# A change to a kernel

A Trainium2 kernel in Tile. Each change is traced through the code before it is run; then its result is given, and at the end why.

## The inputs

From the reference program:

~~~python
D_MODEL = 1024
BATCH = 1
SEQ = 1024
DEPTH = 2
CTX_LEN = 256
GRID_W = 64
N_MIXERS = 2
N_ATTN_LAYERS = (DEPTH + 1) // 2
N_SSD_LAYERS = DEPTH // 2
EPS = 1e-6
ATTN_HEAD_DIM = 64
ATTN_HEADS = D_MODEL // ATTN_HEAD_DIM
ATTN_KV_HEADS = 4
ATTN_GROUP = ATTN_HEADS // ATTN_KV_HEADS
ATTN_WIDTH = ATTN_HEADS * ATTN_HEAD_DIM
ATTN_KV_WIDTH = ATTN_KV_HEADS * ATTN_HEAD_DIM
ATTN_IN = 2 * ATTN_WIDTH + 2 * ATTN_KV_WIDTH
WINDOW = 128
BLOCK = 128
ROPE_BASE = 10000.0
SSD_WIDTH = 2 * D_MODEL
SSD_HEAD_DIM = 64
SSD_HEADS = SSD_WIDTH // SSD_HEAD_DIM
SSD_GROUPS = 8
SSD_HEADS_PER_GROUP = SSD_HEADS // SSD_GROUPS
SSD_STATE = 128
SSD_CONV = 5
SSD_CHUNK = 128
SSD_CONV_DIM = SSD_WIDTH + 2 * SSD_GROUPS * SSD_STATE
SSD_IN = SSD_WIDTH + SSD_CONV_DIM + 2 * SSD_HEADS
kernel_name = "hybrid_swa_ssd_diffusion_prefix"
_drawn_inputs = setup_inputs
def setup_inputs(seed: int = 0) -> dict:
    key = jax.random.key(seed)
    ks = jax.random.split(key, 20)
    f32 = jnp.float32
    nrm = lambda k, shape, s: jax.random.normal(k, shape, f32) * s
    dt0 = jnp.exp(jax.random.uniform(ks[12], (N_SSD_LAYERS, 2, SSD_HEADS), f32,
                                     math.log(1e-3), math.log(1e-1)))
    return {
        'x': nrm(ks[0], (BATCH, SEQ, D_MODEL), 1.0),
        'c': nrm(ks[1], (BATCH, D_MODEL), 1.0),
        'ctx': nrm(ks[2], (BATCH, CTX_LEN, D_MODEL), 1.0),
        'c_ctx': nrm(ks[3], (D_MODEL,), 1.0),
        'w_ada': nrm(ks[4], (DEPTH, D_MODEL, 3 * D_MODEL), 0.5 * D_MODEL ** -0.5),
        'b_ada': nrm(ks[5], (DEPTH, 3 * D_MODEL), 0.02),
        'attn_w_in': nrm(ks[6], (N_ATTN_LAYERS, D_MODEL, ATTN_IN), D_MODEL ** -0.5),
        'attn_sink': nrm(ks[7], (N_ATTN_LAYERS, ATTN_HEADS), 0.5),
        'attn_w_out': nrm(ks[8], (N_ATTN_LAYERS, ATTN_WIDTH, D_MODEL), ATTN_WIDTH ** -0.5),
        'ssd_w_in': nrm(ks[9], (N_SSD_LAYERS, D_MODEL, SSD_IN), D_MODEL ** -0.5),
        'ssd_conv_w': nrm(ks[10], (N_SSD_LAYERS, SSD_CONV, SSD_CONV_DIM), SSD_CONV ** -0.5),
        'ssd_conv_b': nrm(ks[11], (N_SSD_LAYERS, SSD_CONV_DIM), 0.02),
        'ssd_dt_bias': dt0 + jnp.log(-jnp.expm1(-dt0)),
        'ssd_a_log': jnp.log(jax.random.uniform(ks[13], (N_SSD_LAYERS, 2, SSD_HEADS), f32, 1.0, 16.0)),
        'ssd_d': 1.0 + nrm(ks[14], (N_SSD_LAYERS, SSD_HEADS), 0.1),
        'ssd_norm_w': 1.0 + nrm(ks[15], (N_SSD_LAYERS, SSD_WIDTH), 0.1),
        'ssd_w_out': nrm(ks[16], (N_SSD_LAYERS, SSD_WIDTH, D_MODEL), SSD_WIDTH ** -0.5),
        'final_norm_w': 1.0 + nrm(ks[17], (D_MODEL,), 0.1),
    }
def setup_inputs(seed=0):
    import zlib
    import numpy as np
    out = dict(_drawn_inputs(seed))
    spreads = {}
    factors = {'ctx': 3.868, 'attn_sink': 8.0, 'ssd_conv_b': 6.717, 'ssd_d': 4.949}
    for name, (base, spread) in spreads.items():
        noise = np.random.default_rng([zlib.crc32(name.encode()), seed]).standard_normal(out[name].shape)
        drawn = base * np.exp(spread * noise) if base else spread * noise
        out[name] = __import__('jax').numpy.asarray(drawn.astype(out[name].dtype))
    for name, factor in factors.items():
        out[name] = (out[name] * factor).astype(out[name].dtype)
    return out
~~~

## The kernel

This version passes the check below. Parts that the changes do not touch are left out, as marked.

~~~python
from collections import deque
from contextlib import ExitStack
import concourse.bass as bass
import concourse.tile as tile
from concourse import mybir
from concourse._compat import with_exitstack
from concourse.masks import make_identity
F32 = mybir.dt.float32
BF16 = mybir.dt.bfloat16
F32R = mybir.dt.float32r
AF = mybir.ActivationFunctionType
ALU = mybir.AluOpType
PSUM = bass.MemoryType.PSUM
DRAM = bass.MemoryType.DRAM
P = 128
D = 1024
KT = D // P
LAT = 1024
CTX = 256
# ... lines 20 to 22 left out
TT = [(0, 512), (512, 512), (1024, 256)]
# ... lines 24 to 28 left out
R = 4
HP = 64
NST = 128
NCH = LAT // P
NCC = CTX // P
SW = 2048
BUFS = dict(
    wr=2, wh=2, wl=2, arow=1, rr512=2, sqt=3, ut=3, ar=3, ah=2, al=2,
    pj=1, S=2, pt=2, pv=1,
    rope_b=2, qf=3, qh=3, ql=2, kHH=2, kLL=2, qs=2, sgt=2, sm=7, mx=2, nm=2, es=2, sums=2, ph=2, pl=2, co=1, ot=2,
    oraw=3, h1=2, h1k=8, wada=6, gq=1, sqa=1,
    cacc=2, cctx=1, bT=2, cT=2, xn4=4, xn2=1, bn4=4, bn2=1, sz=2, xw=2, hf=2, hx=2, M=2, bw=2, y2=1, xs=1, uT=2, pj2=2, psX=3, sk=2, dg=2,
)
G0 = 4
AHEAD = 1
PACE = 4
PARTS = 8
SLACK = (0, 0, 0)
QC = 5
TAILP = (3, 7)
N512, N256 = 0.229, 0.120
FRONT = 4 * 48 * N512 + 3 * 24 * N256 + 8 * 24 * N256
# ... lines 51 to 56 stand in the diff
    def __init__(self):
        self.q, self.late, self.now, self.lag = deque(), deque(), 0.0, 0.0
    def extend(self, steps):
        self.q.extend(steps)
    append = lambda self, step: self.q.append(step)
    def pop(self):
        if not self.q:
            self.late.popleft()[1]()
            return
        f = self.q.popleft()
        if isinstance(f, tuple):
            self.late.extend((self.now + f[0], x) for x in f[1])
        else:
            f()
    def run(self, cost):
# ... lines 72 to 76 left out
        while self.late and self.late[0][0] <= self.now:
            self.late.popleft()[1]()
    def drain(self, n):
        while n and (self.q or self.late):
# ... lines 81 to 84 left out
class Kernel:
    def __init__(self, ctx, tc, a, dump=None):
        self.ctx, self.tc, self.nc, self.a = ctx, tc, tc.nc, a
        self.dump = dump or {}
        self.n = 0
    def pool(self, name, bufs=1, space=None, ctx=None, side=None):
        kw = {} if side is None else {"side": side}
        if space is not None:
            kw["space"] = space
        if space != DRAM:
            kw["reuse_waits"] = "tile"
        return (ctx or self.ctx).enter_context(self.tc.tile_pool(name=name, bufs=bufs, **kw))
    def t(self, pool, shape, dt, tag, bufs=None):
        self.n += 1
        kw = {"bufs": bufs or BUFS.get(tag, 1)}
        return pool.tile(shape, dt, tag=tag, name=f"{tag}_{self.n}", **kw)
    def build(self):
        nc, a = self.nc, self.a
        t = self.t
        self.cp = self.pool("const")
        self.up = self.pool("u")
        self.dr = self.pool("dram", space=DRAM)
        cp = self.cp
        self.ident = t(cp, [P, P], F32, "ident")
# ... lines 109 to 129 left out
    def load_cond(self, p):
        nc, t, cp = self.nc, self.t, self.cp
# ... lines 132 to 134 left out
        nc.scalar.activation(th, cc, AF.Tanh, scale=0.5)
# ... lines 136 to 142 left out
    def adaln_col(self, layer, n, pool, ps):
        nc, t = self.nc, self.t
        st = {}
        def step(k):
            if k == 0:
                st["ps"] = t(ps, [P, 512], F32, "aps", 2)
            raw = t(pool, [P, 4, P], F32, ("wh", "wl")[k // 4])
# ... lines 150 to 153 left out
                    nc.tensor.matmul(st["ps"][32 * j : 32 * j + 32], self.cs[:, k - 3 + j, :], st[k - 3 + j].rearrange("p a c -> p (a c)"), start=k == 3, stop=k == KT - 1)
        def fin():
            row = t(self.pq, [P, 512], F32, "qf")
# ... lines 157 to 171 left out
    def split_w(self, raw, shape, eng=None, pool=None):
# ... lines 173 to 177 left out
        (eng or nc.vector).tensor_tensor(l, raw, h, op=ALU.subtract)
        return h, l
    def load_w(self, src, kt=KT, cols=P, eng=None, pool=None):
        raw = self.t(self.wp, [P, kt, cols], F32, "wr")
        self.nc.sync.dma_start(raw, src.rearrange("p (k c) -> p k c", k=kt))
        return self.split_w(raw, [P, kt, cols], eng, pool)
    def mm3(self, ps, pairs, first=True, last=True):
# ... lines 185 to 189 left out
    def proj(self, pspool, w, i, tag="pj", m=P):
        return self.proj_h(pspool, [w], self.uH, self.uL, i, tag, m)
    def load_halves(self, src, eng=None):
# ... lines 193 to 195 left out
        for _ in self.proj_g(out, pspool, ws, rH, rL, i, tag, m):
# ... lines 197 to 201 left out
        ps = self.t(pspool, [P, 1024 if tag == "S" else 512], F32, tag)
# ... lines 203 to 208 left out
    def rstd(self, pool, pspool, sq, n, width):
        nc = self.nc
        ps = self.t(pspool, [P, 512], F32, "pj")
        nc.tensor.matmul(ps[:, :n], self.ones, sq, start=True, stop=True)
        r = self.t(pool, [P, n], F32, "sqa")
        nc.scalar.activation(r, ps[:, :n], AF.Sqrt, bias=self.eps, scale=1.0 / width)
        nc.vector.reciprocal(r, r)
        return r
    def sumsq(self, pool, parts, n):
        nc = self.nc
        acc = self.t(pool, [P, n], F32, "sqa")
# ... lines 220 to 228 left out
        self.uH[i] = self.t(self.up, [P, KT, TT[i][1]], F32R, f"uH{i}")
        self.uL[i] = self.t(self.up, [P, KT, TT[i][1]], F32R, f"uL{i}")
# ... lines 231 to 237 left out
        nc.scalar.activation(h, h, AF.Identity, bias=sh, scale=sc)
# ... lines 239 to 243 left out
    def layer0(self):
# ... lines 245 to 247 left out
        self.psA = self.pool("psA", space=PSUM, ctx=cps)
        NB = (LAT + CTX) // P
        self.uH, self.uL = [None] * 3, [None] * 3
# ... lines 251 to 255 left out
        self.wp = self.pool("wq", ctx=cw)
        p = self.pq = self.pool("qp", ctx=cw)
        c0 = ExitStack()
# ... lines 259 to 281 left out
    def rstd_c(self, pool, acc, n, width, size=512, rout=None, dout=None):
        nc, t, ps = self.nc, self.t, self.psA
        pn = t(ps, [P, 512], F32, self.ptag)
        for b in range(n // P):
            nc.tensor.matmul(pn[:, b : b + 1], acc[:, b * P : (b + 1) * P], self.ones[:, 0:1], start=True, stop=True)
        return self.rstd_n(pool, pn, n, width, size, rout, dout)
    def rstd_n(self, pool, pn, n, width, size=512, rout=None, dout=None):
        nc, t, ps = self.nc, self.t, self.psA
        nb = n // P
        rc = t(pool, [P, 4], F32, "rc", 2)[:, :nb]
        nc.scalar.activation(rc, pn[:, :nb], AF.Identity, bias=self.eps, scale=1.0 / width)
        nc.gpsimd.tensor_tensor(rc, rc, self.half.broadcast_to([P, nb]), op=ALU.pow)
        dg = t(*(dout or (pool, [P, 512], F32, "sqt"))).rearrange("p (b n) -> p b n", b=4)[:, :nb]
        nc.vector.tensor_tensor(dg, self.ident.unsqueeze(1).broadcast_to([P, nb, P]), rc.unsqueeze(2).broadcast_to([P, nb, P]), op=ALU.mult)
# ... lines 296 to 300 left out
    def ada0(self, n, raw, ps):
        nc, t = self.nc, self.t
        pj = t(ps, [P, 512], F32, "aps", 2)
# ... lines 304 to 306 left out
        row = t(self.p0, [P, 512], F32, "arow")
# ... lines 308 to 310 left out
    def norm0(self, c0, p, wvp):
        nc, t, a = self.nc, self.t, self.a
        ps = self.psA
# ... lines 314 to 316 left out
        def load_x(i):
            u = self.up
            src = self.xin(i).rearrange("(k p) n -> p k n", p=P)
# ... lines 320 to 332 left out
        def load_nat(i):
            nat[i] = []
            for b in range(TT[i][1] // P):
                x = t(p1, [P, 2, 512], F32, "wada").rearrange("p a n -> p (a n)")
                src = a["xN"][512 + b * P : 512 + (b + 1) * P] if i == 1 else a["ctxN"][b * P : (b + 1) * P]
# ... lines 338 to 353 left out
        acc = t(p1, [P, 512], F32, "sqa")
        nc.scalar.activation(acc, hs[0][0], AF.Square)
        for k in range(1, KT):
            sq = t(p1, [P, 512], F32, "sqt")
# ... lines 358 to 362 left out
        pj = [t(ps, [P, 512], F32, "pj") for _ in range(G0)]
# ... lines 364 to 390 left out
        with last():
# ... lines 392 to 394 left out
            for q in range(4):
                raw = t(p1, [P, 2, 256], F32, "wvr", 3)
# ... lines 397 to 422 left out
        nc.vector.stream_shuffle(b, ps, mask=[(j + 16) % 32 for j in range(32)])
# ... lines 424 to 431 left out
    def qk(self, p, pj, i, l=None):
# ... lines 433 to 453 left out
    def g_out(self, p, pj, x, i, tag="qf"):
# ... lines 455 to 464 left out
    def qkvg(self, p, wk, wv, wvp):
        nc, t, a = self.nc, self.t, self.a
        ps = self.psA
# ... lines 468 to 473 left out
        def kproj(x, i):
            s, n = TT[i]
            h, _ = self.qk(p, self.proj_h(ps, wk[x], self.uH, self.uL, i), i, self.kL[x][:, s : s + n])
# ... lines 477 to 518 left out
        ps = self.psA
# ... lines 520 to 558 left out
    def att_back(self, p, st, oH, oL, tick):
        nc, t = self.nc, self.t
        ps = self.psA
        j, b, i, o, kb, sms, sg, rs = st
        pv = t(ps, [P, 512], F32, "pv")
        for x, bb in enumerate(kb):
            pt = t(ps, [P, R, P], F32, "pt")
# ... lines 566 to 576 left out
        pt = t(ps, [P, 512], F32, "pt")
        for e in range(2):
            nc.tensor.transpose(pt[:, e * P : (e + 1) * P], rs[:, e].rearrange("p x d -> p (x d)"), self.ident)
        nc.vector.tensor_mul(sg, sg, pt[:, : 2 * P].rearrange("p (a n) -> p a n", a=2))
        co = t(p, [HD, 512], F32, "co")
        nc.scalar.copy(co, pv[HD:, :])
# ... lines 583 to 585 left out
        nc.gpsimd.tensor_tensor(ot, ot, sg, op=ALU.mult)
        oh = oH[i][:, 2 * j : 2 * j + 2, o : o + P]
        nc.scalar.copy(oh, ot)
        nc.gpsimd.tensor_tensor(oL[i][:, 2 * j : 2 * j + 2, o : o + P], ot, oh, op=ALU.subtract)
    def attention(self, c0, ckv):
        nc, t, a = self.nc, self.t, self.a
        ps = self.psA
        p = self.pool("att", ctx=c0)
        BUFS.update(wr=2, wh=3, wl=3, sqt=2)
        self.wp = self.pool("wo", ctx=c0)
        cq = ExitStack()
        pq = self.pool("qp1", ctx=cq)
# ... lines 598 to 603 left out
        def qg1(src, out, x):
            w = self.load_halves(a[src][x], nc.gpsimd)
            yield
            pj = []
            yield from self.proj_g(pj, ps, w, self.uH, self.uL, 1, parts=PARTS)
            out(pq, pj[0], x, 1)
        def out_steps(i):
            s, n = TT[i]
            c = 0 if i < 2 else 1
            st = {}
            def one(m):
                p = self.po
                w = self.load_halves(a["wo"][m], nc.gpsimd)
                yield
                h1 = t(self.o1, [P, n], F32, "h1k") if i == 1 else t(p, [P, n], F32, "h1")
                if i == 1:
                    st[m] = h1
                nc.sync.dma_start(h1, self.xin(i)[m * P : (m + 1) * P, :])
                out = []
                yield from self.proj_g(out, ps, w, oH, oL, i, "S" if i == 1 and m % 3 else "pj", parts=1 if i == 1 else PARTS)
                pj = out[0]
                nc.vector.scalar_tensor_tensor(h1, in0=pj[:, :n], scalar=self.mod[0][:, 16 + m, c : c + 1], in1=h1, op0=ALU.mult, op1=ALU.add)
                nc.sync.dma_start(self.h_d[m][i], h1)
                if m == 0:
                    st["acc"] = t(p, [P, n], F32, "sqa")
                    nc.scalar.activation(st["acc"], h1, AF.Square)
# ... lines 630 to 640 stand in the diff
                        h = st[k]
                    else:
                        h = t(p, [P, n], F32, "h1")
                        nc.sync.dma_start(h, self.h_d[k][i])
                    self.modulate(1, h, r, i, k)
            return [lambda m=m: one(m) for m in range(KT)] + [fin]
        pr = [lambda x=x: qg1("wq", self.q_out, x) for x in range(8)] + [lambda x=x: qg1("wg", self.g_out, x) for x in range(8)]
        fill = {2: pr[:QC], 0: pr[QC:], 1: out_steps(2) + out_steps(0)}
        total = {2: QC * PARTS, 0: (16 - QC) * PARTS, 1: 16 * PARTS + 2}
# ... lines 650 to 655 left out
        def tick(flush=False):
            nonlocal cur, nxt
            seen[i] += 1
            while done[i] < (total[i] if flush else min(total[i], -(-total[i] * seen[i] // count[i]))):
                with self.tc.high_priority(offset=-300), self.tc.issue_after(self.last[max(-len(self.last), -PACE)]):
                    if cur is None:
                        cur = nxt or fill[i].pop(0)()
                        if nxt is None:
# ... lines 664 to 672 left out
        for x, (i, j, b) in enumerate(units):
            if oH[i] is None:
                if i == 1:
# ... lines 676 to 679 left out
                    self.po = self.pool("op", ctx=c0)
                n = TT[i][1]
                oH[i] = t(self.up, [P, KT, n], F32R, f"uH{i}")
                oL[i] = t(self.up, [P, KT, n], F32R, f"uL{i}")
            if x + AHEAD < len(units):
                pend.append(self.att_front(p, x + AHEAD, *units[x + AHEAD]))
            self.att_back(p, pend.pop(0), oH, oL, tick)
        tick(True)
        ckv.close()
        self.cf = ExitStack()
        self.pf = self.pool("front", ctx=self.cf, side="right")
        self.cdt = ExitStack()
# ... lines 692 to 700 stand in the diff
                self.dump_split("u1", self.uH[i], self.uL[i], i, n, s)
    def layer1(self, c0):
        with ExitStack() as c1:
            self.ssd(c1)
    def ssd_consts(self, p):
        nc, t, a = self.nc, self.t, self.a
        ps = self.psA
        NT = NCH + NCC
        dr = self.dr
# ... lines 710 to 717 left out
        self.dsk = t(p, [P, 32], F32, "dsk")
        nc.sync.dma_start(self.dsk, a["ssd_d"].broadcast_to([P, 32]))
        self.vf = t(p, [P, NCH, 32], F32, "vf")
        self.vd = t(p, [P, NCH, 32], F32, "vd")
        self.eacs = t(p, [P, NCH, 64], F32, "eacs")
        self.dtdec = t(p, [P, NT, 64], F32, "dtdec")
        self.dtb = t(p, [P, NCH, 32], F32, "dtb")
        self.eal = t(p, [P, 64, NT], F32, "eal")
        self.acs_d = t(dr, [64, LAT], F32, "acs")
# ... lines 727 to 812 stand in the diff
        def tap(j):
            a, b = max(lo, 2 - j), min(hi, n + 2 - j)
            nc.vector.scalar_tensor_tensor(acc[:, a:b], in0=raw[:, a + j - 2 : b + j - 2], scalar=self.cw[:, x, j : j + 1], in1=acc[:, a:b], op0=ALU.mult, op1=ALU.add)
        return steps + [lambda j=j: tap(j) for j in (0, 1, 3, 4)]
    def silu(self, raw, acc):
        nc = self.nc
        return [lambda: nc.scalar.activation(raw, acc, AF.Tanh),
                lambda: nc.vector.scalar_tensor_tensor(acc, in0=raw, scalar=1.0, in1=acc, op0=ALU.add, op1=ALU.mult)]
    def front(self, g, st, post, first=None):
        nc, t, a = self.nc, self.t, self.a
        ps, p, pf = self.psA, self.ps_, self.pf
        uH, uL = self.uH, self.uL
        def weights(src, kt, cols):
            w = {}
            raw = t(self.wp, [P, kt, cols], F32, "wr")
            nc.sync.dma_start(raw, src.rearrange("p (k c) -> p k c", k=kt))
            def high():
                w["h"] = t(self.wp, [P, kt, cols], F32R, "wh")
                nc.scalar.copy(w["h"], raw)
            def low():
                w["l"] = t(self.wp, [P, kt, cols], F32R, "wl")
                nc.vector.tensor_sub(w["l"], raw, w["h"])
            w["steps"] = [high, low]
            return w
        def need(w):
            while "l" not in w:
                post.pop()
        def wx(x):
            return lambda: weights(a["w_x"][x], KT, P)
        def wz(q):
            return lambda: weights(a["w_z"][g, q], 4, 256)
        def natural(raw, acc, dst, o, n):
            steps = []
            def tr(lo, hi):
                for x in range(lo, hi):
                    nc.tensor.transpose(raw[:, x * P : (x + 1) * P], acc[:, x * P : (x + 1) * P], self.ident)
            def ev(d, lo, hi):
                nc.scalar.copy(d[:, :, o : o + P], raw[:, lo * P : hi * P].rearrange("p (c n) -> p c n", n=P))
            for d, lo, hi in dst:
                steps.append(lambda lo=lo, hi=hi: tr(lo, hi))
                steps.append(lambda d=d, lo=lo, hi=hi: ev(d, lo, hi))
            return [(LATE, steps)]
        tiles = [(16 + g, "bT"), (2 * g, 0), (2 * g + 1, 1), (24 + g, "cT")]
        st["xn"] = [t(p, [P, 4, R * HP], F32, "xn4") for _ in range(2)] + [t(p, [P, NCC, R * HP], F32, "xn2")]
        st["bn"] = [t(p, [P, 4, NST], F32, "bn4") for _ in range(2)] + [t(p, [P, NCC, NST], F32, "bn2")]
        st["sz"] = []
        loads = [wx(x) for x, _ in tiles] + [wz(0), wz(1)]
        w = first or loads[0]()
        if first is None:
            post.extend(w["steps"])
        for n, (x, kind) in enumerate(tiles):
            need(w)
            cur, w = w, loads[n + 1]()
            nat = {"bT": ("bn", 0), 0: ("xn", 0), 1: ("xn", P)}.get(kind)
            wh, wl = cur["h"], cur["l"]
            if nat:
                raw = t(ps, [P, 512], F32, "psD")[:, :CTX]
                for k in range(KT):
                    for y, (l, r) in enumerate(((wh, uH), (wh, uL), (wl, uH))):
                        nc.tensor.matmul(raw, l[:, k, :], r[2][:, k, :], start=k + y == 0, stop=k == KT - 1 and y == 2)
                        yield N256
                acc = t(pf, [P, CTX], F32, "cctx")
# ... lines 875 to 887 stand in the diff
            def done(kind=kind, acc=acc):
                st[kind] = acc
            post.append((LATE, [done]) if nat else done)
        need(w)
        w0, w = w, loads[5]()
        post.extend(w["steps"])
        for i in range(2):
            pj = t(ps, [P, 4, 256], F32, "pj2")
            for q in range(2):
                ww = (w0, w)[q]
                need(ww)
                for c in range(4):
                    for k in range(4):
                        u, v = uH[i][:, 4 * q + k, c * P : (c + 1) * P], uL[i][:, 4 * q + k, c * P : (c + 1) * P]
                        for y, (l, r) in enumerate(((u, ww["h"]), (u, ww["l"]), (v, ww["h"]))):
                            nc.tensor.matmul(pj[:, c], l, r[:, k, :], start=c % 2 + q + k + y == 0, stop=c % 2 == 1 and q == 1 and k == 3 and y == 2)
                            yield N256
                if i == 1 and q == 0 and g + 1 < G:
                    st["next"] = weights(a["w_x"][16 + g + 1], KT, P)
                    post.extend(st["next"]["steps"])
            sz = t(p, [P, 4, 256], F32, "sz")
            def tanh(sz=sz, pj=pj):
                nc.scalar.activation(sz, pj, AF.Tanh, scale=0.5)
            def prod(sz=sz, pj=pj):
                nc.vector.scalar_tensor_tensor(sz, in0=sz, scalar=1.0, in1=pj, op0=ALU.add, op1=ALU.mult)
                st["sz"] += [sz[:, x] for x in range(4)]
            post.extend([tanh, prod])
    def ssd(self, c0):
        nc, t, a = self.nc, self.t, self.a
# ... lines 917 to 923 stand in the diff
        ps2 = self.pool("scan", ctx=c0)
        ys = []
        for x in range(2):
            y = t(ps2, [P, 260], F32, f"y{x}")
            nc.vector.memset(y[:, 256:257], 16.0 * (4.0 * EPS) ** 0.5)
            ys.append(y)
        def hd(d, g):
            return slice(32 * d + 4 * g, 32 * d + 4 * g + 4)
        def X(st, c):
            return st["xn"][c // 4][:, c % 4, :]
        def B(st, c):
            return st["bn"][c // 4][:, c % 4, :]
        def xweight(st, g, c, d):
            xw = t(ps2, [P, R, HP], F32, "xw")
            nc.gpsimd.tensor_tensor(xw, X(st, c).rearrange("p (r h) -> p r h", r=R),
                                    self.dtdec[:, c, hd(d, g)].unsqueeze(2).broadcast_to([P, R, HP]), op=ALU.mult)
            return xw
        def decay(hn, h, g, c, d):
            nc.gpsimd.tensor_tensor(hn, h, self.eal[:, hd(d, g), c].unsqueeze(2).broadcast_to([P, R, HP]), op=ALU.mult)
        def flat(x):
            return x.rearrange("p r h -> p (r h)")
        def states(g, st):
            st["hb"] = {}
            jobs = [(0, 8), (0, 9), (1, 9), (1, 8)] + [(1, c) for c in range(NCH - 1, 0, -1)]
            xw = {}
            h = None
            for n, (d, c) in enumerate(jobs):
                if n == 0:
                    xw[0] = xweight(st, g, c, d)
                    yield
# ... lines 954 to 960 left out
                if n in (0, 2):
                    h = t(ps2, [P, R, HP], F32, "hx")
                    nc.scalar.copy(h, sv)
                else:
                    if n == 1:
                        hn = t(ps2, [P, R, HP], F32, "hf0")
                    else:
                        o = NCH - 1 if n == 3 else c - 1
                        hn = t(ps2, [P, R, HP], F32, f"hb{o if g % 2 == 0 else NCH - 1 - o}")
                    decay(hn, h, g, c, d)
                    nc.vector.tensor_add(hn, hn, sv)
                    if n == 1:
                        st["hf"] = hn
                    else:
                        st["hb"][o] = h = hn
                yield
# ... lines 977 to 990 left out
        def slot(n, st, fill, tick):
# ... lines 992 to 1010 left out
            y2 = t(ps2, [P, 2, R, HP], F32, "y2")
# ... lines 1012 to 1015 left out
            xs = t(ps2, [P, R, HP], F32, "xs")
            dg = t(ps2, [P, 1], F32, "dg")
            nc.vector.tensor_tensor_reduce(out=flat(xs)[:, :P], in0=pcb, in1=self.ident, scale=1.0, scalar=0.0, op0=ALU.mult, op1=ALU.add, accum_out=dg)
            sk = t(ps2, [P, R], F32, "sk")
            late = nc.vector.scalar_tensor_tensor(sk, in0=self.dtb[:, c, 4 * g : 4 * g + 4], scalar=dg, in1=self.dsk[:, 4 * g : 4 * g + 4], op0=ALU.mult, op1=ALU.add)
# ... lines 1021 to 1023 left out
            nc.gpsimd.tensor_tensor(xs, xc, sk.unsqueeze(2).broadcast_to([P, R, HP]), op=ALU.mult)
            nc.gpsimd.tensor_tensor(yv, y2[:, 0], y2[:, 1], op=ALU.add)
            last = nc.gpsimd.tensor_tensor(yv, yv, xs, op=ALU.add)
            if n + 1 < G * NCH:
                with self.tc.issue_after(last.ins):
                    offset(n + 1, bw[n + 1])
            yd = t(ps, [P, 512], F32, "psX")
            for r in range(R):
                nc.tensor.matmul(yd[:, r * HP : (r + 1) * HP], M[:, r], X(st, c)[:, r * HP : (r + 1) * HP], start=True, stop=True)
            if self.tail is not None:
                self.tail(t(ps, [P, 512], F32, "psX"))
            fill(1)
            tick()
            if n + 2 < G * NCH:
                fw[n + 2] = load_rows(n + 2, 0, "M")
            if n + 1 < G * NCH:
                with self.tc.issue_after(late.ins):
# ... lines 1041 to 1044 left out
            ss = t(ps2, [P, 1], F32, "ss", 2)
            nc.scalar.activation(y2.rearrange("p d r h -> p (d r h)")[:, :257], y[:, :257], AF.Square, scale=1.0 / 16.0, accum_out=ss)
            nc.gpsimd.tensor_tensor(ss, ss, self.half, op=ALU.pow)
            fill(2)
            if n + 1 < G * NCH:
                decays(n + 1, fw[n + 1], 1)
            nc.scalar.activation(yf, yf, AF.Copy, scale=ss)
            if c < NCH - 2:
                st["xw"] = xweight(st, g, c + 1, 0)
            tick()
            fill(3)
            tick()
            fill(4)
            tick()
            def tail(pt):
                uT = t(ps2, [P, 2, P], F32, "uT")
                for e in range(2):
                    nc.tensor.transpose(pt[:, e * P : (e + 1) * P], yf[:, e * P : (e + 1) * P], self.ident)
                    nc.scalar.activation(uT[:, e], pt[:, e * P : (e + 1) * P], AF.Copy, scale=self.nw[:, 2 * g + e : 2 * g + e + 1])
# ... lines 1064 to 1069 stand in the diff
        merge(fw[0], bw.pop(0))
        done = 0.0
        chain = None
        for cost in self.front(0, st, post):
            post.run(cost)
            done += cost
            if 1 in st and chain is None:
                chain = states(0, st)
                mark = done
            if chain is not None and done - mark > 1.6:
                next(chain, None)
                mark = done
        post.flush()
        for _ in chain:
            pass
# ... lines 1085 to 1087 left out
        with ExitStack():
            for g in range(G):
                nst = {}
                if g < G - 1:
                    work, total = self.front(g + 1, nst, post, st.get("next")), FRONT
                else:
                    cf.close()
                    post.flush()
                    work, total = self.ssd_out(self.pool("out", ctx=c0, side="right"), [(p, [P, 2, 512], F32, "xn4")] * 4, p, ps2, post), OUT * 0.85
                spent = 0.0
                chain = None
                def run(until):
                    nonlocal spent
                    while spent < until:
                        cost = next(work, None)
                        if cost is None:
                            return
                        spent += cost
                        post.run(cost)
# ... lines 1107 to 1111 left out
                for c in range(NCH):
                    def fill(x):
                        run(total * (c + sum(SEGS[: x + 1]) / sum(SEGS)) / NCH)
                    slot(g * NCH + c, st, fill, tick)
                if g < G - 1:
                    run(1e9)
                    while 1 not in nst or not nst["sz"]:
                        post.pop()
# ... lines 1120 to 1124 left out
        for _ in work:
            pass
    def ssd_out(self, p, spare, sp, sc, post):
        nc, t, a = self.nc, self.t, self.a
        ps = self.psA
# ... lines 1130 to 1133 left out
        def weights(m, k0, k1):
            w = []
            for e in range(2):
                lo, hi = max(k0, 8 * e), min(k1, 8 * e + 8)
                if lo < hi:
                    wh, wl = self.load_w(a["w_so"][m, e][:, (lo - 8 * e) * P : (hi - 8 * e) * P], hi - lo)
                    w += [(wh[:, x], wl[:, x]) for x in range(hi - lo)]
            return w
# ... lines 1142 to 1152 left out
        def square(m, s, n, hm, first, dve):
# ... lines 1154 to 1156 left out
            else:
                sq = t(sp, [P, 512], F32, "bn4")[:, :n]
                nc.scalar.activation(sq, hm, AF.Square)
                (nc.vector if dve else nc.gpsimd).tensor_tensor(self.acc, self.acc, sq, op=ALU.add)
        def tail(s, n, h, r, k, m0):
# ... lines 1162 to 1167 left out
            src = h[m0] if k == 1 else pair[m0][:, :, s - 512 : s - 512 + n]
            dst = a["out"][m0 * P : (m0 + k) * P, s : s + n]
            nc.sync.dma_start(dst if k == 1 else dst.rearrange("(a p) n -> p a n", p=P), src)
        sweeps = [(0, 0, range(7)), (0, 1, range(8)), (0, 0, range(7, 8)), (1, 0, range(8))]
        pairs = [(mg, q) for _, mg, qs in sweeps for q in qs]
        order = [(i, k) for i in range(2) for k in range(16)]
        ws, feats, dst, ready, put = [], [], {}, set(), [0]
# ... lines 1175 to 1178 left out
        def load():
            if len(ws) < len(pairs):
                raw = t(self.wp, [P, 2, 512], F32, "wr")
# ... lines 1182 to 1196 left out
        def split():
            n = put[0]
            if n < len(feats):
                put[0] += 1
                hi, lo = dst[order[n]]
# ... lines 1202 to 1212 left out
        for _ in range(2):
            split()
        j = 0
        for n, (i, mg, qs) in enumerate(sweeps):
# ... lines 1217 to 1224 left out
            for q in qs:
# ... lines 1226 to 1230 left out
                for z in range(2):
# ... lines 1232 to 1241 left out
                    hi, lo = dst[i, k]
                    for x in range(4):
                        sl = slice(x * P, (x + 1) * P)
# ... lines 1245 to 1259 left out
        acc, hs = {}, {512: {}, 768: {}}
# ... lines 1261 to 1287 left out
    def dump_split(self, name, h, l, i, n, s):
        nc = self.nc
        x = self.t(self.wp, [P, KT, P], F32, "wr")
        for q in range(n // P):
            sl = slice(q * P, (q + 1) * P)
            x = self.t(self.wp, [P, KT, P], F32, "wr")
            nc.vector.tensor_add(x, h[:, :, sl], l[:, :, sl])
            nc.sync.dma_start(self.dump[name][:, s + q * P : s + (q + 1) * P].rearrange("(k p) n -> p k n", p=P), x)
@with_exitstack
def body(ctx, tc, a, dump=None):
    k = Kernel(ctx, tc, a, dump)
    k.build()
def rope_tables():
    import numpy as np
    pos = np.arange(LAT)
    row, col = pos // 64, pos % 64
    half = 32
    inv = (np.float32(10000.0) ** (-np.arange(0, half, 2, dtype=np.float32) / np.float32(half))).astype(np.float32)
    cos = np.zeros((P, LAT), np.float32)
    sin = np.zeros((P, LAT), np.float32)
    for p in range(P):
        d = p % 64
        pp = row if d < 32 else col
        ang = pp.astype(np.float32) * inv[d % 16]
        cos[p] = np.cos(ang)
        sin[p] = np.sin(ang) * (-1.0 if d % 32 < 16 else 1.0)
    return cos, sin
def layout(i):
    import numpy as np
    def tiles(w, cols=P):
        k, n = w.shape
        return np.ascontiguousarray(w.reshape(k // P, P, n // cols, cols).transpose(2, 1, 0, 3)).reshape(n // cols, P, -1)
    d = {}
    d["xT"] = np.ascontiguousarray(i["x"][0].T)
    d["xN"] = np.ascontiguousarray(i["x"][0])
    d["ctxN"] = np.ascontiguousarray(i["ctx"][0])
    d["ctxT"] = np.ascontiguousarray(i["ctx"][0].T)
    cc = np.stack([i["c"][0], i["c_ctx"]], -1)
    d["cc"] = np.ascontiguousarray(cc.reshape(KT, P, 2).transpose(1, 0, 2)).reshape(P, -1)
    d["w_ada"] = np.ascontiguousarray(i["w_ada"].reshape(2, KT, P, 6, 512).transpose(0, 3, 1, 2, 4))
    d["bada"] = np.ascontiguousarray(i["b_ada"].reshape(2, 24, P).transpose(2, 0, 1)).reshape(P, 48)
    w = i["attn_w_in"][0]
    d["wq"] = tiles(w[:, :1024])
    d["wk"] = tiles(w[:, 1024:1280])
    d["wv"] = np.ascontiguousarray(w[:, 1280:1536].reshape(2, 4, P, 256).transpose(0, 2, 1, 3)).reshape(2, P, 1024)
    perm = np.concatenate([np.arange(h * HD, (h + 1) * HD) for j in range(KV) for e in range(2) for h in (4 * j + e, 4 * j + 2 + e)])
    d["wg"] = tiles(w[:, 1536:][:, perm])
    d["wo"] = tiles(i["attn_w_out"][0][perm])
    d["sink"] = np.ascontiguousarray(i["attn_sink"].reshape(1, HEADS))
    d["cos"], d["sin"] = rope_tables()
    q = np.arange(P)[:, None]
    k = np.arange(P)[None, :]
    lm = np.where(k < q, np.float32(NEG), np.float32(0))
    rm = np.where(k > q, np.float32(NEG), np.float32(0))
    z = np.zeros((P, P), np.float32)
    d["mask"] = np.concatenate([lm, z, rm, z, z, lm, z, z, z], 1).astype(np.float32)
# ... lines 1344 to 1356 stand in the diff
    return d
def kernel(**inputs):
    import numpy as np
    import concourse.bacc as bacc
    from concourse.bass_utils import run_bass_kernel_spmd
    arrays = layout({k: np.asarray(v) for k, v in inputs.items()})
    nc = bacc.Bacc("TRN2", target_bir_lowering=False, num_devices=1)
    a = {n: nc.dram_tensor(n, x.shape, mybir.dt.from_np(x.dtype), kind="ExternalInput").ap() for n, x in arrays.items()}
    a["out"] = nc.dram_tensor("out", (D, LAT), F32, kind="ExternalOutput").ap()
# ... lines 1366 to 1368 left out
    return np.ascontiguousarray(r.results[0]["out"].T)[None]
~~~

## The check

Each version is built for the chip and then run in the instruction-level simulator with its race detector on. The run must end, and the outputs must be finite and agree with the reference within bounds. A version can fail by a data race, a semaphore race, a deadlock, NaN or inf, wrong values, a read of memory that it has not written, or a refusal by the build. The simulator fills memory that was never written with NaN and refuses most reads of bytes that still belong to an earlier tile. Tile gives a tile its slot at its first write; tiles of one tag take their slots in the order in which the code first writes them, while other ready work may be reordered; a deadlock over slots is found when the kernel is built. The race detector takes semaphore waits and drains, with what follows from them, as order. Queue order serves between TensorE's matmuls and transposes, except in the row-tile case below; on another engine it does not order a compute instruction's write after an earlier compute instruction's read, whatever the distance. It also counts as data races, when nothing orders them, two engines on one PSUM bank and 32-partition quadrant, reads included; two matmuls from different row tiles of one tiling mode into one bank and quadrant; and two Pool instructions in which different Q7 cores both read or both write the same 16 partitions, the cores being counted from each operand's start partition. A wait on an engine's compute instruction covers its earlier compute instructions. Most reads of SBUF or PSUM bytes last written under another tensor's name are refused, padding included.

## Change 1, to the kernel above

~~~diff
--- before.py
+++ after.py
@@ -51,6 +51,7 @@
 OUT = 4 * 30 * 3 * N512
 POST = 0.5
 LATE = 3.0
+DTLATE = 18.0
 SEGS = (1.5, 2.0, 2.0, 2.2, 2.2)
 _STOP = None
 class Queue:
@@ -630,11 +631,11 @@
                 else:
                     sq = t(p, [P, n], F32, "ut")
                     nc.scalar.activation(sq, h1, AF.Square)
-                    nc.gpsimd.tensor_tensor(st["acc"], st["acc"], sq, op=ALU.add)
+                    (nc.vector if i == 1 else nc.gpsimd).tensor_tensor(st["acc"], st["acc"], sq, op=ALU.add)
             def fin():
                 yield
                 p = self.po
-                r = self.rstd(p, ps, st["acc"], n, D)
+                r = self.rstd_c(p, st["acc"], n, D, rout=(p, [P, n], F32, "sqa"), dout=(p, [P, 512], F32, "dg0"))
                 self.alloc_u(i)
                 for k in range(KT):
                     if i == 1:
@@ -692,9 +693,15 @@
         self.pdt = self.pool("dtp", ctx=self.cdt, side="right")
         with ExitStack() as c1:
             self.o1 = self.pool("o1", ctx=c1, side="right")
-            for f in out_steps(1):
+            steps = out_steps(1)
+            for f in steps[:-1]:
                 for _ in f():
                     pass
+            self.dt_setup()
+            for i in (2, 0):
+                self.dt_project(i, "pj")
+            for _ in steps[-1]():
+                pass
         BUFS.update(wr=2, wh=2, wl=2)
         if "u1" in self.dump:
             for i, (s, n) in enumerate(TT):
@@ -727,86 +734,108 @@
         self.before = t(p, [P, P], mybir.dt.int32, "before")
         nc.vector.memset(self.before, 1)
         nc.gpsimd.affine_select(out=self.before, in_=self.before, pattern=[[-1, P]], compare_op=ALU.is_gt, fill=0, base=0, channel_multiplier=1)
-        eal_d = t(dr, [1, 64, NT], F32, "eald")
+        self.eal_d = t(dr, [1, 64, NT], F32, "eald")
+        self.dt_chain(0, self.pdt)
+        steps = self.dt_chain(1, self.pool("dtp2", ctx=self.cdt, side="right"))
+        nc.sync.dma_start(self.eal, self.eal_d.broadcast_to([P, 64, NT]))
+        return steps
+    def dt_setup(self):
+        nc, t, a = self.nc, self.t, self.a
         q = self.pdt
-        wr = t(self.wp, [P, KT, P], F32, "wr")[:, :, :64]
+        wr = t(q, [P, KT, P], F32, "wdtr")
         nc.sync.dma_start(wr, a["w_dt"].rearrange("p (k c) -> p k c", k=KT))
-        wh = t(q, [P, KT, 64], F32R, "wdth")
+        wh = t(q, [P, KT, P], F32R, "wdth")
         nc.scalar.copy(wh, wr)
-        wl = t(q, [P, KT, 64], F32R, "wdtl")
+        wl = t(q, [P, KT, P], F32R, "wdtl")
         nc.vector.tensor_sub(wl, wr, wh)
-        db = t(q, [64, 1], F32, "db")
-        nc.sync.dma_start(db, a["dt_bias"])
-        al = t(q, [64, 1], F32, "al")
-        nc.sync.dma_start(al, a["a_log"])
-        nc.scalar.activation(al, al, AF.Exp)
-        nc.vector.tensor_scalar_mul(al, al, -1.0)
-        keep = t(q, [64, 6, P], F32, "keep")
+        self.wdt = wh, wl
+        self.dtbias = t(q, [P, 1], F32, "db")
+        nc.sync.dma_start(self.dtbias, a["dt_bias"])
+        self.aneg = t(q, [P, 1], F32, "al")
+        nc.sync.dma_start(self.aneg, a["a_log"])
+        nc.scalar.activation(self.aneg, self.aneg, AF.Exp)
+        nc.vector.tensor_scalar_mul(self.aneg, self.aneg, -1.0)
+        keep = t(q, [P, 3, P], F32, "keep")
         nc.vector.memset(keep, 1.0)
-        nc.vector.memset(keep[:32, :, 0:1], 0.0)
-        nc.vector.memset(keep[32:, :, P - 1 : P], 0.0)
-        keep = keep.rearrange("p c n -> p (c n)")
-        dts = t(q, [64, LAT + CTX], F32, "dt")
-        where = {0: 0, 2: 512, 1: 768}
-        for i in (2, 0, 1):
-            n = TT[i][1]
-            pj = self.proj(ps, (wh, wl), i, tag="psX", m=64)
-            nc.scalar.activation(dts[:, where[i] : where[i] + n], pj[:64, :n], AF.Identity, bias=db)
-        for lo, n, chunks in ((0, 768, (0, 1, 2, 3, 8, 9)), (768, 512, (4, 5, 6, 7))):
-            nb = n // P
-            dt = dts[:, lo : lo + n]
-            if lo:
-                q = self.pool("dtp2", ctx=self.cdt, side="right")
-            w1, w2, w3 = [t(q, [64, n], F32, x) for x in ("w1", "w2", "w3")]
-            nc.vector.scalar_tensor_tensor(w1, in0=dt, scalar=-1.0, in1=dt, op0=ALU.mult, op1=ALU.min)
-            nc.scalar.activation(w1, w1, AF.Exp)
-            nc.vector.tensor_scalar_add(w2, w1, 1.0)
-            nc.vector.tensor_scalar_add(w3, w2, -1.0)
-            nc.vector.tensor_sub(w1, w1, w3)
-            nc.scalar.activation(w2, w2, AF.Ln)
-            nc.scalar.activation(w3, w2, AF.Exp, scale=-1.0)
-            nc.vector.tensor_mul(w1, w1, w3)
-            nc.vector.tensor_add(w1, w1, w2)
-            nc.vector.scalar_tensor_tensor(dt, in0=dt, scalar=0.0, in1=w1, op0=ALU.max, op1=ALU.add)
-            ln = w2
-            nc.vector.tensor_scalar_max(ln, dt, 1.0e-38)
-            nc.scalar.activation(ln, ln, AF.Ln)
-            da = w1
-            nc.vector.tensor_scalar(out=da, in0=dt, scalar1=al, scalar2=None, op0=ALU.mult)
-            acs = w3
-            nc.vector.tensor_tensor_scan(out=acs[:32], data0=keep[:32, :n], data1=da[:32], initial=0.0, op0=ALU.mult, op1=ALU.add)
-            nc.vector.tensor_tensor_scan(out=acs[32:, ::-1], data0=keep[32:, :n][:, ::-1], data1=da[32:, ::-1], initial=0.0, op0=ALU.mult, op1=ALU.add)
-            nc.sync.dma_start(self.acs_d[:, chunks[0] * P : chunks[0] * P + 512], acs[:, :512])
-            av = acs.rearrange("p (c n) -> p c n", n=P)
-            tot = t(q, [64, 6], F32, "tot")[:, :nb]
-            nc.vector.tensor_copy(tot[:32], av[:32, :, P - 1])
-            nc.vector.tensor_copy(tot[32:], av[32:, :, 0])
-            et = t(q, [64, 6], F32, "et")[:, :nb]
-            nc.scalar.activation(et, tot, AF.Exp)
-            nc.sync.dma_start(eal_d[0][:, chunks[0] : chunks[0] + 4], et[:, :4])
-            if nb > 4:
-                nc.sync.dma_start(eal_d[0][:, 8:10], et[:, 4:])
-            nc.vector.tensor_sub(ln, ln, acs)
-            dd = w1
-            nc.vector.tensor_sub(dd.rearrange("p (c n) -> p c n", n=P), tot.unsqueeze(2).broadcast_to([64, nb, P]), av)
-            nc.scalar.activation(dd, dd, AF.Exp)
-            nc.vector.tensor_mul(dd, dd, dt)
-            ea = t(q, [64, n], F32, "ea")
-            nc.scalar.activation(ea, acs, AF.Exp)
-            for b, c in enumerate(chunks):
-                sl = slice(b * P, (b + 1) * P)
-                pt = t(ps, [P, 256], F32, "psX")
-                nc.tensor.transpose(pt[:, 0:64], dd[:, sl], self.ident[:64, :64])
-                nc.scalar.copy(self.dtdec[:, c, :], pt[:, 0:64])
+        nc.vector.memset(keep[:64, :, 0:1], 0.0)
+        nc.vector.memset(keep[64:, :, P - 1 : P], 0.0)
+        self.keep = keep.rearrange("p c n -> p (c n)")
+        self.dts = [t(q, [P, n], F32, f"dt{x}") for x, n in enumerate((384, 256))]
+    def dt_project(self, i, tag):
+        nc = self.nc
+        n = TT[i][1] // 2
+        pj = self.proj(self.psA, self.wdt, i, tag=tag)
+        dst = self.dts[1] if i == 1 else self.dts[0][:, 128 * i : 128 * i + n] if i else self.dts[0][:, :n]
+        for q in range(4):
+            sl = slice(32 * q, 32 * q + 32)
+            nc.scalar.activation(dst[sl], pj[sl, q % 2 * n : q % 2 * n + n], AF.Identity, bias=self.dtbias[sl])
+    def dt_chain(self, x, q):
+        nc, t = self.nc, self.t
+        ps, dt = self.psA, self.dts[x]
+        n = (384, 256)[x]
+        nb = n // P
+        w1, w2, w3 = [t(q, [P, n], F32, y) for y in ("w1", "w2", "w3")]
+        nc.vector.scalar_tensor_tensor(w1, in0=dt, scalar=-1.0, in1=dt, op0=ALU.mult, op1=ALU.min)
+        nc.scalar.activation(w1, w1, AF.Exp)
+        nc.vector.tensor_scalar_add(w2, w1, 1.0)
+        nc.vector.tensor_scalar_add(w3, w2, -1.0)
+        nc.vector.tensor_sub(w1, w1, w3)
+        nc.scalar.activation(w2, w2, AF.Ln)
+        nc.scalar.activation(w3, w2, AF.Exp, scale=-1.0)
+        nc.vector.tensor_mul(w1, w1, w3)
+        nc.vector.tensor_add(w1, w1, w2)
+        nc.vector.scalar_tensor_tensor(dt, in0=dt, scalar=0.0, in1=w1, op0=ALU.max, op1=ALU.add)
+        ln = w2
+        nc.vector.tensor_scalar_max(ln, dt, 1.0e-38)
+        nc.scalar.activation(ln, ln, AF.Ln)
+        da = w1
+        nc.vector.tensor_scalar(out=da, in0=dt, scalar1=self.aneg, scalar2=None, op0=ALU.mult)
+        acs = w3
+        nc.vector.tensor_tensor_scan(out=acs[:64], data0=self.keep[:64, :n], data1=da[:64], initial=0.0, op0=ALU.mult, op1=ALU.add)
+        nc.vector.tensor_tensor_scan(out=acs[64:, ::-1], data0=self.keep[64:, :n][:, ::-1], data1=da[64:, ::-1], initial=0.0, op0=ALU.mult, op1=ALU.add)
+        for y in range(4):
+            d, s = y // 2, 512 * x + 256 * (y % 2)
+            nc.sync.dma_start(self.acs_d[32 * d : 32 * d + 32, s : s + 256], acs[32 * y : 32 * y + 32, :256])
+        av = acs.rearrange("p (c n) -> p c n", n=P)
+        tot = t(q, [P, 3], F32, "tot")[:, :nb]
+        nc.vector.tensor_copy(tot[:64], av[:64, :, P - 1])
+        nc.vector.tensor_copy(tot[64:], av[64:, :, 0])
+        et = t(q, [P, 3], F32, "et")[:, :nb]
+        nc.scalar.activation(et, tot, AF.Exp)
+        for y in range(4):
+            d, h = y // 2, y % 2
+            row = self.eal_d[0][32 * d : 32 * d + 32]
+            nc.sync.dma_start(row[:, 4 * x + 2 * h : 4 * x + 2 * h + 2], et[32 * y : 32 * y + 32, :2])
+            if x == 0:
+                nc.sync.dma_start(row[:, 8 + h : 9 + h], et[32 * y : 32 * y + 32, 2:])
+        nc.vector.tensor_sub(ln, ln, acs)
+        dd = w1
+        nc.vector.tensor_sub(dd.rearrange("p (c n) -> p c n", n=P), tot.unsqueeze(2).broadcast_to([P, nb, P]), av)
+        nc.scalar.activation(dd, dd, AF.Exp)
+        nc.vector.tensor_mul(dd, dd, dt)
+        ea = t(q, [P, n], F32, "ea")
+        nc.scalar.activation(ea, acs, AF.Exp)
+        def pairs(tile, d, c, step):
+            return tile[:, c : c + step + 1 : step, 32 * d : 32 * d + 32]
+        def block(b):
+            sl = slice(b * P, (b + 1) * P)
+            c, step = (4 * x + b, 2) if b < 2 else (8, 1)
+            pt = t(ps, [P, 512], F32, "psX").rearrange("p (k d h r) -> p k d h r", k=4, d=2, h=2)
+            srcs = (dd, ea, dt, ln) if c < NCH else (dd,)
+            for k, src in enumerate(srcs):
+                nc.tensor.transpose(pt[:, k].rearrange("p d h r -> p (d h r)"), src[:, sl], self.ident)
+            for d in range(2):
+                nc.scalar.copy(pairs(self.dtdec, d, c, step), pt[:, 0, d])
                 if c < NCH:
-                    nc.tensor.transpose(pt[:, 64:128], ea[:, sl], self.ident[:64, :64])
-                    nc.tensor.transpose(pt[:, 128:192], dt[:, sl], self.ident[:64, :64])
-                    nc.scalar.copy(self.eacs[:, c, :], pt[:, 64:128])
-                    nc.scalar.copy(self.dtb[:, c, :], pt[:, 160:192])
-                    nc.tensor.transpose(pt[:, 192:256], ln[:, sl], self.ident[:64, :64])
-                    nc.scalar.copy(self.vf[:, c, :], pt[:, 192:224])
-                    nc.vector.tensor_sub(self.vd[:, c, :], pt[:, 224:256], self.vf[:, c, :])
-        nc.sync.dma_start(self.eal, eal_d.broadcast_to([P, 64, NT]))
+                    nc.scalar.copy(pairs(self.eacs, d, c, step), pt[:, 1, d])
+            if c < NCH:
+                nc.scalar.copy(pairs(self.dtb, 0, c, step), pt[:, 2, 1])
+                nc.scalar.copy(pairs(self.vf, 0, c, step), pt[:, 3, 0])
+                nc.vector.tensor_sub(pairs(self.vd, 0, c, step), pt[:, 3, 1], pairs(self.vf, 0, c, step))
+        if x:
+            return [lambda b=b: block(b) for b in range(nb)]
+        for b in (2, 0, 1):
+            block(b)
     def taps(self, x, raw, acc, lo, hi, n):
         nc = self.nc
         steps = [lambda: nc.scalar.activation(acc[:, lo:hi], raw[:, lo:hi], AF.Identity, scale=self.cw[:, x, 2:3], bias=self.cb[:, x : x + 1])]
@@ -875,13 +904,14 @@
                 post.extend(self.taps(x, raw, acc, 0, CTX, CTX) + self.silu(raw, acc) + natural(raw, acc, [(st[nat[0]][2], 0, 2)], nat[1], 2))
             raw = t(ps, [P, LAT], F32, "pj2")
             acc = t(pf, [P, LAT], F32, "cacc") if nat and kind != "bT" else t(p, [P, LAT], F32, kind)
-            for k in range(KT):
-                for y, (l, r) in enumerate(((wh, uH), (wh, uL), (wl, uH))):
-                    for i in range(2):
-                        nc.tensor.matmul(raw[:, 512 * i : 512 * i + 512], l[:, k, :], r[i][:, k, :], start=k + y == 0, stop=k == KT - 1 and y == 2)
-                        yield N512
-                if k == 3:
-                    post.extend(w["steps"])
+            for q in ((0,), (1,)) if g == 0 and n == 0 else ((0, 1),):
+                for k in range(KT):
+                    for y, (l, r) in enumerate(((wh, uH), (wh, uL), (wl, uH))):
+                        for i in q:
+                            nc.tensor.matmul(raw[:, 512 * i : 512 * i + 512], l[:, k, :], r[i][:, k, :], start=k + y == 0, stop=k == KT - 1 and y == 2)
+                            yield N512
+                    if k == 3 and q[0] == 0:
+                        post.extend(w["steps"])
             post.extend(self.taps(x, raw, acc, 0, LAT, LAT) + self.silu(raw, acc))
             if nat:
                 post.extend(natural(raw, acc, [(st[nat[0]][i], 4 * i, 4 * i + 4) for i in range(2)], nat[1], 8))
@@ -917,7 +947,7 @@
         ps = self.psA
         self.uN_d = [t(self.dr, [2, P, P * NCH], F32, f"uN{g}") for g in range(G)]
         self.wp = self.pool("ws", ctx=c0)
-        self.ssd_consts(self.pool("ssdc", ctx=c0))
+        late = self.ssd_consts(self.pool("ssdc", ctx=c0))
         self.cdt.close()
         cf, pf = self.cf, self.pf
         p = self.ps_ = self.pool("sfront", ctx=c0)
@@ -1064,6 +1094,7 @@
                 nc.sync.dma_start(self.uN_d[g][:, :, cs].rearrange("e p n -> p e n"), uT)
             self.tail = tail
         post = Queue()
+        post.extend([(DTLATE + 4.0 * x, [f]) for x, f in enumerate(late)])
         st = {}
         fw, bw = [{n: load_rows(n, d, tag) for n in range(2)} for d, tag in enumerate(("M", "bw"))]
         offset(0, bw[0])
@@ -1344,13 +1375,14 @@
     w = i["ssd_w_in"][0]
     d["w_z"] = np.ascontiguousarray(w[:, :SW].reshape(2, 4, P, G, 256).transpose(3, 0, 2, 1, 4)).reshape(G, 2, P, 1024)
     d["w_x"] = tiles(w[:, SW : SW + 4096])
-    d["w_dt"] = tiles(w[:, SW + 4096 :], 64)[0]
+    twice = np.concatenate([np.arange(32 * x, 32 * x + 32) for x in (0, 0, 1, 1)])
+    d["w_dt"] = tiles(w[:, SW + 4096 :][:, twice])[0]
     d["conv_w"] = np.ascontiguousarray(i["ssd_conv_w"][0].reshape(5, 32, P).transpose(2, 1, 0)).reshape(P, 160)
     d["conv_b"] = np.ascontiguousarray(i["ssd_conv_b"][0].reshape(32, P).T)
     d["norm_w"] = np.ascontiguousarray(i["ssd_norm_w"][0].reshape(16, P).T)
     d["ssd_d"] = np.ascontiguousarray(i["ssd_d"].reshape(1, 32))
-    d["dt_bias"] = np.ascontiguousarray(i["ssd_dt_bias"].reshape(64, 1))
-    d["a_log"] = np.ascontiguousarray(i["ssd_a_log"].reshape(64, 1))
+    d["dt_bias"] = np.ascontiguousarray(i["ssd_dt_bias"].reshape(64)[twice].reshape(P, 1))
+    d["a_log"] = np.ascontiguousarray(i["ssd_a_log"].reshape(64)[twice].reshape(P, 1))
     d["w_so"] = np.ascontiguousarray(i["ssd_w_out"][0].reshape(2, 8, P, 8, P).transpose(3, 0, 2, 1, 4)).reshape(8, 2, P, 1024)
     d["w_sk"] = np.ascontiguousarray(i["ssd_w_out"][0].reshape(8, 2, P, 2, 512).transpose(3, 0, 2, 1, 4)).reshape(2, 8, P, 1024)
     d["final_w"] = np.ascontiguousarray(i["final_norm_w"].reshape(KT, P).T)
~~~

### Trace

1. The hunks, in order.
 - `DTLATE = 18.0`: a constant.
 - `out_steps`: the sum of squares moves to `nc.vector` for `i == 1`. `fin` calls `rstd_c` with `rout` tag `sqa` and a new tag `dg0`.
 - After attention: `steps[:-1]` of `out_steps(1)`, then `dt_setup`, `dt_project` for 2 and 0, then the last step.
 - `ssd_consts`: the dt code is split into `dt_setup`, `dt_project`, `dt_chain`. 64 rows become 128 (each direction twice), and `dts` becomes two tiles, `dt0` [128, 384] and `dt1` [128, 256]. The chunk 4 to 7 transposes are returned as closures.
 - `front`: for g = 0, n = 0 the matmuls run one 512-column half after the other.
 - `ssd`: `late` takes the closures and `post` gets them with delays 18 and 22.
 - `layout`: `w_dt`, `dt_bias`, `a_log` are repeated through `twice`.

2. The square sum. `(nc.vector if i == 1 else nc.gpsimd).tensor_tensor(st["acc"], st["acc"], sq, op=ALU.add)` has SBUF operands starting at partition 0 on VectorE, so it is legal. Its writer is the Square activation and its reader the column-sum matmul, with semaphores from Tile. Closed.

3. `rstd_c` in `fin`. Does `r` in tag `sqa` (bufs 1) collide with `st["acc"]`, which has the same tag? The matmuls `acc[:, b * P : (b + 1) * P]` read `acc` into `pn`, and `rc` and `dg` follow from `pn`. A result derived from `dg` is therefore first written after the last read of `acc`, and the slot can pass on. For n = 256, nb = 2, and `dg` is a [128, 2, 128] slice of a [128, 512] tile. The remaining lines of `rstd_n` and the value of `self.ptag` are left out, so nothing is concluded about the bank used. No fault is shown.

4. `layout`. `twice` is 0..31, 0..31, 32..63, 32..63. Rows 0-31 and 32-63 are direction 0; rows 64-95 and 96-127 are direction 1. `w_dt` becomes [128, 1024], matching `p (k c) -> p k c` with c = 128. The bias vectors become [128, 1], matching `db` and `al`. Closed.

5. `dt_project`. For i = 0, n = 256 and dst is `dts[0][:, :256]`; for i = 2, n = 128 and dst is `dts[0][:, 256:384]`; for i = 1, n = 256 and dst is `dts[1]`. Quadrant q takes columns `q % 2 * n` onwards. So q = 0 and 2 hold the first half, q = 1 and 3 the second. Each ACT copy reads PSUM and writes SBUF in the same 32 partitions with a bias slice there, which is a legal form. The two calls for 2 and 0 fill all 384 columns of `dt0` in all four quadrants. Both need `uH[2]` and `uH[0]`, made by `fin` of `out_steps(2)` and `out_steps(0)`, which `tick(True)` finished earlier. `dt0` closes.

6. Who writes `dt1`? Its creation is `self.dts = [t(q, [P, n], F32, f"dt{x}") for x, n in enumerate((384, 256))]`, which writes nothing. The writing line is `nc.scalar.activation(dst[sl], ...)` in `dt_project`, with `dst` equal to `self.dts[1]` only when `i == 1`. The callers must be listed. The only call is `for i in (2, 0): self.dt_project(i, "pj")`. `dt_project` is a name the diff introduces, so unchanged left-out lines cannot call it unless a hunk put the call there. The hunk in `ssd_consts` goes from `self.eal_d = ...` straight to `self.dt_chain(0, self.pdt)` and then `steps = self.dt_chain(1, ...)`. The hunk in `ssd` calls `ssd_consts` and nothing else. The removed loop was `for i in (2, 0, 1):`, and its third trip has no successor. Thus no call with `i == 1` exists.

7. Who reads `dt1`? In `dt_chain(1, ...)`, `dt = self.dts[1]`, n = 256, and the first use is `nc.vector.scalar_tensor_tensor(w1, in0=dt, scalar=-1.0, in1=dt, ...)`. This reads 128 × 256 floats. The first write to that tile comes later in the same chain: `nc.vector.scalar_tensor_tensor(dt, in0=dt, scalar=0.0, in1=w1, ...)`, itself reading `dt`. Could an earlier writer use the same name? `dt_setup` writes `wdth`, `wdtl`, `db`, `al` and `keep` only, and `dt_chain(0)` writes only `dts[0]`. So the read finds no data under `dt1`. Whatever bytes the tile is given, they are unwritten or belong to an earlier tile. The finding holds on every schedule, because the missing writer is not a matter of order.

8. The remaining dt indexing. In `dt_chain(0)`, block 0 gives chunks 0 and 2, block 1 gives 1 and 3, and block 2 with step 1 gives 8 and 9. In the late chain, block 0 gives 4 and 6 and block 1 gives 5 and 7. `pairs` at c = 5 slices 5:8:2, inside 8 chunks. Four transposes fill one 2 KiB bank as 4 × 128 fp32. Each one's `first_mm` clears only bits, not data, as the Trainium skill's PSUM page states, and none accumulates. `acs_d` receives 256 columns at 512x + 256h and `eald` two chunks per half plus 8 + h. The indices agree.

9. The late closures. `(18, [f0])` and `(22, [f1])` reach the front of `late` when `need(w)` pops them. `late` is a first-in queue, so the first tile's `natural` steps wait for 22 as well. Meanwhile tile 1 asks for `psD` (bufs 1) at about 13.9. The old tile's transposes need only its finished `cctx`, and its copies need only those transposes. They are ready work that can go ahead of the matmuls waiting for the slot, so no cycle appears. `states` waits for `1 in st`, after three tiles (about 41.6), so chunk 4 to 7 of `dtdec` is traced as written by then.

10. Pool lifetime. `self.cdt.close()` runs before `post` starts, yet the closures still read `dd`, `ea` and `ln` from `dtp2` and `dt` from `dtp`. Whether the builder keeps those bytes until the late readers is not settled by the printed lines. It is a possible second fault, met after step 7.

11. `front` split for g = 0, n = 0. With q = (0,) then (1,), each 512-column half is its own bank, with start at k + y = 0 and stop at k = 7, y = 2. `post.extend(w["steps"])` runs once, under `q[0] == 0`. Closed.

12. Weighing. Step 7 is certain on every schedule and is met in `dt_chain(1)`, before `front` and the closures run; step 10 is only possible. NaN would follow if the read were let through, but the unwritten read itself comes first. The forecast is a refused read of `dt1`, whose writer, the i = 1 projection, was lost when the loop was split.

Verdict before the run: it reads memory that it has not written, or goes out of bounds (chance of passing: 3 in 100).

### Result

The version read memory that it had not written, or went out of bounds.

~~~text
RuntimeError: Attempt to read data for sbuf tensor dt1_2146_8684 (id: 1567) accessed memory that's potentially conflicting with
  - v_193_673 (line 101, id: 132)
~~~

## Trying a fix

Steps 6 and 7 found it: dt1_2146_8684 (id 1567) is dts[1], which no call fills. v_193_673 (id 132), made by t() at line 101, is the other tile on the bytes read. The missing projection for 1 belongs before dt_chain(1), where uH[1] exists.

~~~diff
--- before.py
+++ after.py
@@ -737,4 +737,5 @@
         self.eal_d = t(dr, [1, 64, NT], F32, "eald")
         self.dt_chain(0, self.pdt)
+        self.dt_project(1, "psX")
         steps = self.dt_chain(1, self.pool("dtp2", ctx=self.cdt, side="right"))
         nc.sync.dma_start(self.eal, self.eal_d.broadcast_to([P, 64, NT]))
~~~

Four quadrant copies now fill all 256 columns of dt1 before dt_chain(1) reads them. The psX tag served this projection before the change and keeps its one-bank shape. It adds one more psX tile to the rotation of three. The larger risk is step 10: the late closures still read dtp and dtp2 tiles after cdt.close(), which Tile's waits must carry; a slot deadlock or a refused read could show there. Chance of passing: 82 in 100.

The patched version passed the check.

The run confirms that filling `dt1` before `dt_chain(1, ...)` cures the fault; the patched version was not run on a chip. The forecast's risk from the late closures did not come about: they still read `dtp` and `dtp2` tiles after `self.cdt.close()`, and neither a deadlock nor a refused read followed. The delayed transposes and the split `dts` stay, so no part of the change is given up. The printed code shows no other lost projection.

## Why change 1 failed

The rule comes from the check: most reads of SBUF or PSUM bytes last written under another tensor's name are refused, so a tile needs a writer of its own before such a read. The old loop `for i in (2, 0, 1):` protected the passing kernel: its third trip filled columns 768 to 1279 of `dts` before either part of the chain read them.

A chip would be harmed, by the code alone (not run): the decay terms of chunks 4 to 7 would be computed from leftover bytes.

The trace in hindsight. The forecast was right, and steps 6 and 7 decided it.

Step 7 has two false counts. "writes `wdth`, `wdtl`, `db`, `al` and `keep` only" omits `wdtr`, loaded by DMA. "writes only `dts[0]`" omits the temporaries, `acs_d`, `eal_d` and the constants; neither list gains `dt1`.

Step 12, "NaN would follow", is false as a certainty: the message names an earlier tile on those bytes, whose values are likely finite.

Step 9 guesses how Tile reorders, and step 3 rests on left-out lines. The patched version keeps both places and passed, so neither is a fault under the check. The pass also settles the doubt of step 10 there: the closures' reads after `self.cdt.close()` are unchanged, and they were accepted.

To carry over. When a loop over row blocks is split among several places, list the trips of the old loop and find each one's new call. Then check that every tile made outside the loop is written before its first read.
